# A change to a kernel

A Trainium2 kernel in Tile. Each change is traced through the code before it is run; then its result is given, and at the end why.

## The inputs

From the reference program:

~~~python
D_MODEL = 1024
BATCH = 1
SEQ = 2048
DEPTH = 1
MIX_WIDTH = D_MODEL
RWKV_WIDTH = MIX_WIDTH // 2
RWKV_HEAD_DIM = 64
RWKV_HEADS = RWKV_WIDTH // RWKV_HEAD_DIM
RWKV_DECAY_LORA = 64
RWKV_AAA_LORA = 64
RWKV_GATE_LORA = 128
RWKV_GN_EPS = 64e-5
GLA_WIDTH = MIX_WIDTH - RWKV_WIDTH
GLA_HEADS = 4
GLA_DV = GLA_WIDTH // GLA_HEADS
GLA_DK = GLA_DV // 2
GLA_KEY_WIDTH = GLA_HEADS * GLA_DK
GLA_GATE_LORA = 16
GLA_GATE_TEMP = 16.0
GLA_CHUNK = 64
CONV_WIDTH = 3
PLE_DIM = 256
D_FF = -(-8 * D_MODEL // (3 * 256)) * 256
NORM_EPS = 1e-6
RWKV_SPLITS = (RWKV_WIDTH, 2 * RWKV_WIDTH, 3 * RWKV_WIDTH,
               3 * RWKV_WIDTH + 2 * RWKV_DECAY_LORA,
               3 * RWKV_WIDTH + 2 * RWKV_DECAY_LORA + RWKV_AAA_LORA)
RWKV_IN_WIDTH = RWKV_SPLITS[-1] + RWKV_GATE_LORA
GLA_SPLITS = (2 * GLA_KEY_WIDTH + GLA_WIDTH, 2 * GLA_KEY_WIDTH + 2 * GLA_WIDTH)
GLA_IN_WIDTH = GLA_SPLITS[-1] + 2 * GLA_GATE_LORA
IN_WIDTH = RWKV_IN_WIDTH + GLA_IN_WIDTH
~~~

The reference program's inputs, by name, type and shape:

~~~text
x: float32 [1, 2048, 1024]
p: float32 [1, 1, 2048, 256]
norm_mix_pre: float32 [1, 1024]
norm_mix_post: float32 [1, 1024]
norm_ffn_pre: float32 [1, 1024]
norm_ffn_post: float32 [1, 1024]
norm_ple: float32 [1, 1024]
w_in: float32 [1, 1024, 3424]
rwkv_mu: float32 [1, 1856]
rwkv_w0: float32 [1, 2, 512]
rwkv_w_up: float32 [1, 2, 64, 512]
rwkv_a0: float32 [1, 512]
rwkv_a_up: float32 [1, 64, 512]
rwkv_g_up: float32 [1, 128, 512]
rwkv_k_k: float32 [1, 512]
rwkv_k_a: float32 [1, 512]
rwkv_r_k: float32 [1, 8, 64]
rwkv_ln_w: float32 [1, 512]
rwkv_ln_b: float32 [1, 512]
gla_conv: float32 [1, 3, 1, 1024]
gla_a_up: float32 [1, 2, 16, 256]
gla_a_b: float32 [1, 2, 256]
gla_norm: float32 [1, 128]
w_out: float32 [1, 1024, 1024]
ffn_gate: float32 [1, 1024, 2816]
ffn_up: float32 [1, 1024, 2816]
ffn_down: float32 [1, 2816, 1024]
ple_proj: float32 [1, 256, 1024]
ple_gate: float32 [1, 1024, 1024]
ple_gate_b: float32 [1, 1024]
~~~

## The kernel

This version passes the check below. Parts that the changes do not touch are left out, as marked.

~~~python
from contextlib import ExitStack
import concourse.bass as bass
import concourse.tile as tile
from concourse import mybir
from concourse.masks import make_identity
F32 = mybir.dt.float32
F32R = mybir.dt.float32r
U8 = mybir.dt.uint8
BF16 = mybir.dt.bfloat16
AF = mybir.ActivationFunctionType
ALU = mybir.AluOpType
PSUM = bass.MemoryType.PSUM
DRAM = bass.MemoryType.DRAM
T = 2048
D = 1024
KT = 8
NQ = 4
TQ = 512
XW = TQ + 2
NFT = 27
DFF = 2816
NFF = DFF // 128
KAPPA = 0.6065306597126334
EPS = 1e-6
GN_EPS = 64e-5
FT_W, FT_AL, FT_G = 0, 1, 2
def ft_rkv(i, p):
    return 3 + 4 * i + p
FT_Q, FT_K, FT_V, FT_GG = 15, 17, 19, 23
PV_MU = 0
PV_W0 = 15
PV_A0 = 23
PV_KK = 27
PV_KA = 31
PV_RK = 35
PV_LNW = 39
PV_LNB = 43
PV_CONV = 47
PV_AB = 71
PV_GN = 75
NPV = 76
class K:
    hp = 400
    order = "h p0 h p1 h p2 h p3".split(), "h h p0 h h p1 p2 p3".split()
def mm3(nc, out, ah, al, bh, bl, start, stop, **kw):
    nc.tensor.matmul(out, ah, bh, start=start, stop=False, **kw)
    nc.tensor.matmul(out, ah, bl, start=False, stop=False, **kw)
    nc.tensor.matmul(out, al, bh, start=False, stop=stop, **kw)
def setup(ctx, tc, k):
    nc = tc.nc
    c = ctx.enter_context(tc.tile_pool(name="const", bufs=1))
    k.const = c
    k.ident = c.tile([128, 128], F32, name="ident")
    make_identity(nc, k.ident)
    k.pv = c.tile([128, NPV], F32, name="pv")
    nc.sync.dma_start(k.pv, k.a["pv"])
    k.dT = c.tile([128, 4, 2, 32], F32, name="dT")
def col(k, i, n=1):
    return k.pv[:, i:i + n]
def phase_a(ctx, tc, k):
    nc = tc.nc
    V, S, G = nc.vector, nc.scalar, nc.gpsimd
    pool = lambda name, bufs=1, **kw: ctx.enter_context(tc.tile_pool(name=name, bufs=bufs, **kw))
# ... lines 64 to 70 left out
    ps = pool("psa", 3, space=PSUM)
# ... lines 72 to 74 left out
    mu1 = c.tile([128, 15], F32, name="mu1")
    V.tensor_scalar(mu1, col(k, PV_MU, 15), -1.0, 1.0, op0=ALU.mult, op1=ALU.add)
    muh = c.tile([128, 15], F32, name="muh")
    V.tensor_scalar(muh, col(k, PV_MU, 15), 0.5, None, op0=ALU.mult)
    w0h = c.tile([128, 8], F32, name="w0h")
    V.tensor_scalar(w0h, col(k, PV_W0, 8), 0.5, None, op0=ALU.mult)
    a0h = c.tile([128, 4], F32, name="a0h")
    V.tensor_scalar(a0h, col(k, PV_A0, 4), -0.5, None, op0=ALU.mult)
    kks = c.tile([128, 4], F32, name="kks")
    V.tensor_scalar(kks, col(k, PV_KK, 4), 0.7071067811865476, None, op0=ALU.mult)
    ka1 = c.tile([128, 4], F32, name="ka1")
    V.tensor_scalar(ka1, col(k, PV_KA, 4), -0.5, 1.0, op0=ALU.mult, op1=ALU.add)
    kah = c.tile([128, 4], F32, name="kah")
    V.tensor_scalar(kah, col(k, PV_KA, 4), -0.5, None, op0=ALU.mult)
    bo = c.tile([128, 128], F32, name="bo")
# ... lines 90 to 92 left out
    m64 = [c.tile([128, TQ], BF16, name=f"m64_{d}") for d in range(2)]
# ... lines 94 to 97 left out
    m128 = c.tile([128, TQ], BF16, name="m128")
# ... lines 99 to 102 left out
    sg16 = c.tile([128, 1], F32, name="sg16")
    V.memset(sg16[0:64], 0.0625)
    V.memset(sg16[64:128], -0.0625)
    nmix = c.tile([128, D], F32, name="nmix")
    nc.sync.dma_start(nmix, a["norm_mix_pre"].to_broadcast([128, D]))
    wup = c.tile([128, 512], F32, name="wup")
    nc.sync.dma_start(wup, a["w_up"])
    aup = c.tile([96, 512], F32, name="aup")
    nc.sync.dma_start(aup, a["a_up"])
    gup = c.tile([128, 512], F32, name="gup")
    nc.sync.dma_start(gup, a["g_up"])
    msk = c.tile([128, 8, 128], U8, name="msk")
    mf = pp.tile([128, TQ], F32, tag="u", bufs=2, name="mf")[:, :128]
    mg = pp.tile([128, TQ], F32, tag="u", bufs=2, name="mg")[:, :128]
    LV = [64, 32, 16, 8, 4, 2, 1]
    V.tensor_copy(msk[:, 7, :], k.ident)
    prev = None
    for li, n in enumerate([128] + LV):
# ... lines 121 to 126 left out
        if li > 0:
            d = pp.tile([128, TQ], F32, tag="s", bufs=2, name="mdiff")[:, :128]
# ... lines 129 to 131 left out
    kz = [c.tile([128, TQ], F32, name=f"kz{li}") for li in range(7)]
    for li in range(7):
        G.memset(kz[li], 0.0)
    SF = c.tile([64, 4, 128], F32, name="SF")
    V.memset(SF, 0.0)
    def weights(ft):
        wr = wp.tile([128, KT, 128], F32, tag="wr", name="wr")
        nc.sync.dma_start(wr, a["w_in"][ft])
        wh = wp.tile([128, KT, 128], F32R, tag="wh", name="wh")
        S.copy(wh, wr)
        wl = wp.tile([128, KT, 128], F32R, tag="wl", name="wl")
        G.tensor_sub(wl, wr, wh.bitcast(F32))
        return wh, wl
    def make_xn(q):
        t0 = q * TQ
        xh = xp.tile([128, KT, XW], F32R, tag="xh", bufs=k.xbufs, name="xh")
        xl = xp.tile([128, KT, XW], F32R, tag="xl", bufs=k.xbufs, name="xl")
        for i in range(5):
            n = 128 if i < 4 else 2
            xt = xp.tile([128, D], F32, tag="xt", bufs=2, name="xt")
# ... lines 152 to 160 left out
            st = xp.tile([128, 2], F32, tag="st", bufs=4, name="st")
            jk = zp.tile([128, D], BF16, tag="z", bufs=3, name="jk")
# ... lines 163 to 166 left out
            if i < 4:
                for g in range(2):
                    pt = ps.tile([128, 512], F32, tag="psz", name="pt")
# ... lines 170 to 175 left out
            else:
                pt = ps.tile([128, 512], F32, tag="psz", name="pt")
# ... lines 178 to 184 left out
    NB = [(0, 258), (258, 256)]
    def zmat(ft, x, tag="z", bufs=3):
        wh, wl = weights(ft)
        xh, xl = x
        z = zp.tile([128, XW], F32, tag=tag, bufs=bufs, name="z")
        for c0, n in NB:
            pz = ps.tile([128, 512], F32, tag="psz", name="pz")
            for j in range(KT):
                mm3(nc, pz[:, :n], wh[:, j], wl[:, j], xh[:, j, c0:c0 + n], xl[:, j, c0:c0 + n], j == 0, j == KT - 1)
            S.copy(z[:, c0:c0 + n], pz[:, :n])
        return z
    def mixed(z, i, out):
        s = pp.tile([128, TQ], F32, tag="s", bufs=2, name="s")
        G.tensor_add(s, z[:, 0:TQ], z[:, 2:TQ + 2])
        V.tensor_scalar(out, z[:, 1:TQ + 1], mu1[:, i:i + 1], None, op0=ALU.mult)
        V.scalar_tensor_tensor(out, s, muh[:, i:i + 1], out, op0=ALU.mult, op1=ALU.add)
        return out
    def tokmajor(f, dst, pool, tag):
        pt = pool.tile([128, 512], F32, tag=tag, name="pt")
        for j in range(4):
            nc.tensor.transpose(pt[:, 128 * j:128 * j + 128], f[:, 128 * j:128 * j + 128], k.ident)
        S.copy(dst, pt)
    def lora(q, x):
        tw = lp.tile([128, TQ], F32, tag="tw", name="tw")
        mixed(zmat(FT_W, x), 0, tw)
        S.activation(tw, tw, AF.Tanh)
        al = lp.tile([128, TQ], F32, tag="al", name="al")
        mixed(zmat(FT_AL, x), 1, al)
        sg = lp.tile([128, TQ], F32, tag="sg", name="sg")
        mixed(zmat(FT_G, x), 2, sg)
        S.activation(sg, sg, AF.Tanh, scale=0.5)
        V.tensor_scalar(sg, sg, 0.5, 0.5, op0=ALU.mult, op1=ALU.add)
        return tw, al, sg
    def rwkv_pair(q, p, x, lo):
# ... lines 219 to 221 left out
        t = lambda tag, bufs=1: pp.tile([128, TQ], F32, tag=tag, bufs=bufs, name=tag)
        cs = slice(p * 128, p * 128 + 128)
# ... lines 224 to 227 left out
        pg = ps2.tile([128, 512], F32, tag="ps2", name="pg")
# ... lines 229 to 239 left out
        pa = ps2.tile([128, 512], F32, tag="ps2", name="pa")
        nc.tensor.matmul(pa, aup[0:64, cs], al[0:64], start=True, stop=True)
        ta = t("ta")
        S.activation(ta, pa, AF.Tanh, bias=a0h[:, p:p + 1], scale=-0.5)
        sq = t("sq")
        S.activation(sq, kr, AF.Square, scale=col(k, PV_KK + p))
        pss = ps2.tile([128, 512], F32, tag="ps2", name="pss")
# ... lines 247 to 249 left out
        S.activation(sq, sq, AF.Exp, scale=-0.5)
# ... lines 251 to 261 left out
        V.scalar_tensor_tensor(rk[h0], r[h0], rks[h0], P1[h0], op0=ALU.mult, op1=ALU.mult)
        V.scalar_tensor_tensor(rk[h1], r[h1], rks[h1], P0[h1], op0=ALU.mult, op1=ALU.mult)
        pb = ps2.tile([128, 512], F32, tag="ps2", name="pb")
# ... lines 265 to 268 left out
        ch = lambda ap: ap.rearrange("p (c t) -> p c t", t=64)
        for d in range(2):
            pu = ps2.tile([128, 512], F32, tag="ps2", name="pu")
# ... lines 272 to 279 left out
            E = pp.tile([128, 8, 65], F32, tag="E", bufs=2, name="E")
# ... lines 281 to 285 left out
            st = pp.tile([128, 8, 2, 64], F32, tag="st", bufs=3, name="st")
# ... lines 287 to 289 left out
            st = pp.tile([128, 8, 2, 64], F32, tag="st", bufs=3, name="st")
# ... lines 291 to 293 left out
    def conv(z, i, out, eng):
        t = gp.tile([128, TQ], F32, tag="cv", bufs=1, name="cv")
        w = lambda j: col(k, PV_CONV + 8 * j + i)
        S.activation(t, z[:, 1:TQ + 1], AF.Identity, scale=w(1))
        V.scalar_tensor_tensor(t, z[:, 0:TQ], w(0), t, op0=ALU.mult, op1=ALU.add)
        V.scalar_tensor_tensor(t, z[:, 2:TQ + 2], w(2), t, op0=ALU.mult, op1=ALU.add)
        s = gp.tile([128, TQ], F32, tag="cs", bufs=2, name="cs")
        S.activation(s, t, AF.Tanh, scale=0.5)
        V.scalar_tensor_tensor(out, s, 1.0, t, op0=ALU.add, op1=ALU.mult)
    def gla(q, x, al):
        ts_ = slice(q * TQ, q * TQ + TQ)
        t = lambda tag, bufs=1, n=TQ: gp.tile([128, n], F32, tag=tag, bufs=bufs, name=tag)
        for i in range(2):
            ab = gp.tile([128, 2, TQ], F32, tag="ab", name="ab")
            bx = gp.tile([128, 2, TQ], F32, tag="bx", name="bx")
            for hh in range(2):
                h = 2 * i + hh
                pg = ps3.tile([128, 512], F32, tag="ps3", name="pgl")
# ... lines 312 to 345 left out
    def gla_head(q, h, b, q2, k2, vt):
        t = lambda tag, bufs=1: gp.tile([128, TQ], F32, tag=tag, bufs=bufs, name=tag)
        F_, B_ = slice(0, 64), slice(64, 128)
# ... lines 349 to 351 left out
        S.activation(qh, b, AF.Exp, scale=sg16)
# ... lines 353 to 357 left out
        S.activation(kh, kh, AF.Exp, scale=0.0625)
# ... lines 359 to 364 left out
        for li in (7, 0, 1, 2, 3, 4, 5, 6):
            pl = ps3.tile([128, 512], F32, tag="ps3", name="pl")
            if li == 7:
                lhs, rhs = k2, q2
            else:
# ... lines 370 to 376 left out
                G.tensor_sub(fv[:, :, n:2 * n], bv[:, :, n:2 * n], mid)
                S.activation(f, f, AF.Exp, scale=0.0625)
                rhs = t("qq", 2)
                G.tensor_mul(rhs, f, q2)
# ... lines 381 to 385 left out
            for j in range(4):
                js = slice(128 * j, 128 * j + 128)
                nc.tensor.matmul(pl[:, js], lhs[:, js], rhs[:, js], start=True, stop=True)
            mk = msk[:, li, :].unsqueeze(1).to_broadcast([128, 4, 128])
            if li == 7:
                V.tensor_tensor(w4(sc), w4(pl), mk7, op=ALU.mult)
            else:
                V.copy_predicated(w4(sc), mk, w4(pl))
        po = ps3.tile([128, 512], F32, tag="ps3", name="po")
        pi = ps3.tile([128, 512], F32, tag="ps3", name="pi")
        for j in range(4):
            js = slice(128 * j, 128 * j + 128)
            nc.tensor.matmul(pi[:, js], kt[:, js], vt[:, js], start=True, stop=True)
        ib = t("ot", 1)
        S.copy(ib[B_], pi[B_])
        nc.sync.dma_start(k.d["ib"][h, :, 4 * q:4 * q + 4], w4(ib)[B_])
        for j in range(4):
            js = slice(128 * j, 128 * j + 128)
            nc.tensor.matmul(po[:, js], sc[:, js], vt[:, js], start=True, stop=False)
            nc.tensor.matmul(po[:, js], qh[F_, js], SF[:, h, :], start=False, stop=True)
            V.scalar_tensor_tensor(SF[:, h, :], SF[:, h, :], k.dec[F_, h, 4 * q + j:4 * q + j + 1], pi[F_, js], op0=ALU.mult, op1=ALU.add)
        ot = t("ot", 1)
        S.activation(ot, po, AF.Copy, scale=1.0 / 64.0)
        nc.sync.dma_start(k.d["o"][q * TQ:q * TQ + TQ, 128 * h:128 * h + 128].rearrange("(j p) f -> p j f", p=128), w4(ot))
    mk7 = k.ident.unsqueeze(1).to_broadcast([128, 4, 128])
    x = make_xn(0)
    for q in range(NQ):
        lo = lora(q, x)
        gg = gla(q, x, lo[1])
        for ev in k.order[q == NQ - 1]:
            if ev[0] == "h":
                next(gg, None)
            elif ev[0] == "p":
                pr = rwkv_pair(q, int(ev[1]), x, lo)
                next(pr)
                if ev[1] == "3" and q + 1 < NQ:
                    xn = make_xn(q + 1)
                next(pr, None)
        if q + 1 < NQ:
            x = xn
def phase_b(ctx, tc, k):
    nc = tc.nc
    V, S, G = nc.vector, nc.scalar, nc.gpsimd
    pool = lambda name, bufs=1, **kw: ctx.enter_context(tc.tile_pool(name=name, bufs=bufs, **kw))
# ... lines 430 to 432 left out
    np_ = pool("nb", 1)
    sp = pool("sb", 2)
    yp = pool("yb", 1)
    ps = pool("psc", 3, space=PSUM)
    psq = pool("psq", 1, space=PSUM)
    psg = pool("psg", 2, space=PSUM)
    psf = pool("psf", 1, space=PSUM)
    mask = []
    for d in range(2):
        m = c.tile([128, 2, 64], F32, name=f"gm{d}")
        V.memset(m, 1.0)
        sgn = 1 if d == 0 else -1
        for hh in range(2):
            for b, op in ((0, ALU.is_gt), (1, ALU.is_ge)):
                v = m[64 * hh:64 * hh + 64, b, :]
                G.affine_select(v, v, pattern=[[sgn, 64]], compare_op=op, fill=0.0, base=0, channel_multiplier=-sgn)
        mask.append(m)
    k.sbt = c.tile([128, 4, 128], F32, name="sbt")
    i64 = c.tile([128, 64], F32, name="i64")
    V.tensor_copy(i64[0:64], k.ident[0:64, 0:64])
    V.tensor_copy(i64[64:128], k.ident[64:128, 64:128])
    NW = 2
    wpi = []
    for i in range(NW):
        w = c.tile([128, 2, 4, 128], F32, name=f"wpi{i}")
        V.memset(w, 0.0)
        V.tensor_copy(w[64:128, 0, :, 64:128], i64[64:128].unsqueeze(1).to_broadcast([64, 4, 64]))
        V.tensor_copy(w[0:64, 1, :, 0:64], i64[0:64].unsqueeze(1).to_broadcast([64, 4, 64]))
        wpi.append(w)
    ubd = [c.tile([128, 16, 128], F32, name=f"ubd{i}") for i in range(2)]
    for u in ubd:
        G.memset(u, 0.0)
    HR = [slice(0, 64), slice(64, 128)]
    adt = []
    for i in range(2):
        ad = c.tile([128, 4, 2, 64], F32, name=f"ad{i}")
        for h in range(2):
            V.tensor_copy(ad[HR[h], :, h, :], i64[HR[h]].unsqueeze(1).to_broadcast([64, 4, 64]))
        adt.append(ad)
    wi = ai = 0
    rows = lambda h, b: slice(64 * h + 32 * b, 64 * h + 32 * b + 32)
    cA, cJ = (2, 3), (0, 5)
    orders = (range(4), range(3, -1, -1))
    def grams(p, d):
        lst = np_.tile([128, 32, 32], F32, tag="lst", name="lst")
        X = {}
        for gi in orders[d]:
            cs = slice(8 * gi, 8 * gi + 8)
            ar = ip.tile([128, 8, 2, 64], F32, tag="ar", name="ar")
            nc.sync.dma_start(ar, k.d["ar"][p, d, :, cs])
            bk = ip.tile([128, 8, 2, 64], F32, tag="bk", name="bk")
            nc.sync.dma_start(bk, k.d["bk"][p, d, :, cs])
            x = xp.tile([128, 8, 6, 64], F32, tag="x", name="x")
            X[gi] = x
            for c4 in range(2):
                sl = slice(4 * c4, 4 * c4 + 4)
                for h in range(2):
                    pg = psg.tile([128, 4, 2, 64], F32, tag="psg", name="pg")
                    for j in range(4):
                        nc.tensor.matmul(pg[:, j], bk[HR[h], 4 * c4 + j], ar[HR[h], 4 * c4 + j], start=True, stop=True)
                    o = x[:, sl, 2:0:-1, :] if h == 0 else x[:, sl, 3:5, :]
                    V.tensor_tensor(o, pg, mask[d].unsqueeze(1).to_broadcast([128, 4, 2, 64]), op=ALU.mult)
                pt = psg.tile([128, 4, 2, 64], F32, tag="psg", name="pt")
                for j in range(4):
                    nc.tensor.transpose(pt[:, j], bk[:, 4 * c4 + j], k.ident)
                for h in range(2):
                    S.copy(x[:, sl, cJ[h], :], pt[:, :, h, :])
            for h in range(2):
                for b in range(2):
                    S.copy(lst[rows(h, b), cs, :], x[rows(h, b), :, cA[h], 32 * b:32 * b + 32])
        return X, lst
    def inverse(p, d, X, lst):
        L = np_.tile([128, 32, 32], F32, tag="L", name="L")
        V.transpose(L, lst.rearrange("p c t -> p t c"))
        U = np_.tile([128, 32, 32], F32, tag="U", name="U")
        V.tensor_copy(U, L)
        tmp = np_.tile([128, 256], F32, tag="tmp", name="tmp")
        E = k.sube
        for s in range(1, 31):
            n = 31 - s
            tv = tmp[:, :n * s].rearrange("p (t u) -> p t u", u=s)
            if d == 0:
                lc, ur, uo = L[:, s + 1:32, s:s + 1], U[:, s:s + 1, 0:s], U[:, s + 1:32, 0:s]
            else:
                q = 31 - s
                lc, ur, uo = L[:, 0:q, q:q + 1], U[:, q:q + 1, q + 1:32], U[:, 0:q, q + 1:32]
            E.tensor_tensor(tv, lc.to_broadcast([128, n, s]), ur.to_broadcast([128, n, s]), op=ALU.mult)
            E.tensor_tensor(uo, uo, tv, op=ALU.add)
        V.memset(U.rearrange("p t s -> p (t s)")[:, 0:1024:33], 1.0)
        return U
    def inverse2(p, d, X, U):
        f, g = (0, 1) if d == 0 else (1, 0)
        ut = np_.tile([128, 32, 32], F32, tag="ut", name="ut")
        V.transpose(ut.rearrange("p c t -> p t c"), U)
        un = np_.tile([128, 32, 32], F32, tag="L", name="un")
        V.transpose(un.rearrange("p c s -> p s c"), U.rearrange("p t s -> p s t"))
        qs = np_.tile([128, 32, 32], F32, tag="U", name="qs")
        for half in range(2):
            hs = slice(16 * half, 16 * half + 16)
            pq = psq.tile([128, 16, 32], F32, tag="psq", name="pq")
            for cc in range(16):
                ch = 16 * half + cc
                for h in range(2):
                    nc.tensor.matmul(pq[rows(h, g), cc], X[ch // 8][rows(h, f), ch % 8, cA[h], 32 * g:32 * g + 32], un[rows(h, f), ch], start=True, stop=True)
            for h in range(2):
                S.copy(qs[rows(h, g), hs], pq[rows(h, g)])
        return ut, qs
    def inverse3(d, half, ut, qs):
        f, g = (0, 1) if d == 0 else (1, 0)
        c0 = 16 * (half ^ d)
        hs = slice(c0, c0 + 16)
        ub = ubd[half]
        pq = psq.tile([128, 16, 32], F32, tag="psq", name="pq2")
        for cc in range(16):
            for h in range(2):
                nc.tensor.matmul(pq[rows(h, f), cc], qs[rows(h, g), c0 + cc], ut[rows(h, g), c0 + cc], start=True, stop=True)
        for h in range(2):
            for b in range(2):
                S.copy(ub[rows(h, b), :, 64 * h + 32 * b:64 * h + 32 * b + 32], ut[rows(h, b), hs])
            S.copy(ub[rows(h, f), :, 64 * h + 32 * g:64 * h + 32 * g + 32], pq[rows(h, f)])
            G.memset(ub[rows(h, g), :, 64 * h + 32 * f:64 * h + 32 * f + 32], 0.0)
    def vgroup(p, cs):
        sv = sp.tile([128, 2, 8, 64], F32, tag="sv", bufs=3, name="sv")
        nc.sync.dma_start(sv[64:128, 0], k.d["v"][2 * p, :, cs])
        nc.sync.dma_start(sv[0:64, 1], k.d["v"][2 * p + 1, :, cs])
        return sv
    def chain(p, d, X, yacc, hook, fill):
        nonlocal wi, ai
        order = list(orders[d])
        gs = lambda gi: slice(8 * gi, 8 * gi + 8)
        SV = {order[0]: vgroup(p, gs(order[0]))}
        first = 0 if d == 0 else 7
        for h in range(2):
            V.memset(SV[order[0]][HR[h], h, first], 0.0)
        for n, gi in enumerate(order):
            cs = gs(gi)
            x = X[gi]
            ub = ubd[n // 2]
            if n == 2:
                hook()
            if n < 3:
                SV[order[n + 1]] = vgroup(p, gs(order[n + 1]))
            for h in range(2):
                nc.sync.dma_start(x[HR[h], :, cA[h], :], k.d["ar"][p, d, HR[h], cs, 0, :])
            pf = [psf.tile([128, 8, 64], F32, tag=f"pf{h}", name="pf") for h in range(2)]
            for c4 in (range(2) if d == 0 else range(1, -1, -1)):
                ad = adt[ai % 2]
                ai += 1
                for h in range(2):
                    nc.sync.dma_start(ad[HR[h], :, 1 - h, :], k.d["ar"][p, d, HR[h], 8 * gi + 4 * c4:8 * gi + 4 * c4 + 4, 1, :])
                pt = ps.tile([128, 4, 128], F32, tag="ps", name="pt1")
                for j in range(4):
                    nc.tensor.transpose(pt[:, j], x[:, 4 * c4 + j, 2:4, :], k.ident)
                t1 = sp.tile([128, 4, 128], F32, tag="t1", name="t1")
                S.copy(t1, pt)
                pw = ps.tile([128, 4, 128], F32, tag="ps", name="pw")
                for j in range(4):
                    nc.tensor.matmul(pw[:, j], ub[:, 8 * (gi % 2) + 4 * c4 + j], t1[:, j], start=True, stop=True)
                w = wpi[wi % NW]
                wi += 1
                for h in range(2):
                    S.copy(w[HR[h], h], pw[HR[h]])
                H = []
                for h in range(2):
                    ph = ps.tile([128, 4, 128], F32, tag="ps", name="ph")
                    for j in range(4):
                        nc.tensor.matmul(ph[:, j], w[:, h, j], x[:, 4 * c4 + j, 4 * h:4 * h + 2, :], start=True, stop=True)
                    Ht = sp.tile([128, 4, 128], F32, tag=f"H{h}", name="Ht")
                    V.tensor_tensor(Ht[HR[h]], ph[HR[h]], ad[HR[h]].rearrange("p c b t -> p c (b t)"), op=ALU.add)
                    S.copy(Ht[HR[1 - h]], ph[HR[1 - h]])
                    H.append(Ht)
                for j in (range(4) if d == 0 else range(3, -1, -1)):
                    ch = 8 * gi + 4 * c4 + j
                    nx = ch + 1 if d == 0 else ch - 1
                    with tc.high_priority(k.hp):
                        for h in range(2):
                            nc.tensor.matmul(pf[h][:, 4 * c4 + j], H[h][:, j], SV[gi][:, h, ch % 8], start=True, stop=True)
                            if 0 <= nx < 32:
                                dc = k.dT[HR[h], p, d, ch:ch + 1]
                                if h == 0:
                                    V.tensor_scalar(SV[nx // 8][HR[h], h, nx % 8], pf[h][HR[h], 4 * c4 + j], dc, None, op0=ALU.mult)
                                else:
                                    S.activation(SV[nx // 8][HR[h], h, nx % 8], pf[h][HR[h], 4 * c4 + j], AF.Copy, scale=dc)
            for h in range(2):
                r = HR[1 - h]
                if d == 0:
                    S.copy(yacc[r, cs], pf[h][r])
                else:
                    V.tensor_tensor(yacc[r, cs], yacc[r, cs], pf[h][r], op=ALU.add)
            if d == 1:
                if todo:
                    todo.pop()()
                todo.append(groupnorm(p, gi, yacc))
            if fill:
                fill.pop(0)()
    def groupnorm(p, gi, yacc):
        cs = slice(8 * gi, 8 * gi + 8)
        y = yacc[:, cs]
        st = yp.tile([128, 8, 3], F32, tag="gst", bufs=2, name="gst")
        V.tensor_reduce(st[:, :, 0], y, axis=mybir.AxisListType.X, op=ALU.add)
        V.tensor_scalar(st[:, :, 0], st[:, :, 0], 1.0 / 64, None, op0=ALU.mult)
        V.tensor_tensor(y, y, st[:, :, 0:1].to_broadcast([128, 8, 64]), op=ALU.subtract)
        sq = psq.tile([128, 8, 64], F32, tag="psq", name="sq")
        S.activation(sq, y, AF.Square)
        V.tensor_reduce(st[:, :, 1], sq, axis=mybir.AxisListType.X, op=ALU.add)
        V.tensor_scalar(st[:, :, 1], st[:, :, 1], 1.0 / 64, GN_EPS, op0=ALU.mult, op1=ALU.add)
        G.tensor_tensor(st[:, :, 2], st[:, :, 1], k.mhalf.to_broadcast([128, 8]), op=ALU.pow)
        rs = st[:, :, 2:3].to_broadcast([128, 8, 64])
        if p % 2 == 0:
            V.tensor_tensor(y, y, rs, op=ALU.mult)
            nc.sync.dma_start(k.d["yn"][p // 2, :, cs], y)
            return lambda: None
        pp = p // 2
        yn = yp.tile([128, 8, 2, 64], F32, tag="yn", bufs=1, name="yn")
        nc.sync.dma_start(yn[:, :, 0], k.d["yn"][pp, :, cs])
        V.tensor_tensor(yn[:, :, 1], y, rs, op=ALU.mult)
        c0 = 512 * gi
        bg = []
        for h in range(2):
            bv = ip.tile([128, 512], F32, tag="bvl", name="bvl")
            gg = ip.tile([128, 512], F32, tag="ggl", name="ggl")
            for u in range(2):
                hd = 4 * pp + 2 * u + h
                nc.sync.dma_start(bv[HR[u]], k.d["bv"][64 * hd:64 * hd + 64, c0:c0 + 512])
                nc.sync.dma_start(gg[HR[u]], k.d["g"][64 * hd:64 * hd + 64, c0:c0 + 512])
            bg.append((bv, gg))
        return lambda: features(pp, yn, bg, c0)
    def features(pp, yn, bg, c0):
        v4 = lambda ap: ap.rearrange("p (j t) -> p j t", t=64)
        for b in range(2):
            pt = ps.tile([128, 4, 2, 64], F32, tag="ps", name="pty")
            for j in range(4):
                nc.tensor.transpose(pt[:, j], yn[:, 4 * b + j], k.ident)
            for h in range(2):
                v = v4(bg[h][0][:, 256 * b:256 * b + 256])
                V.scalar_tensor_tensor(v, pt[:, :, 1 - h, :], col(k, PV_LNW + 2 * pp + h), v, op0=ALU.mult, op1=ALU.add)
        for h in range(2):
            bv, gg = bg[h]
            V.scalar_tensor_tensor(bv, bv, col(k, PV_LNB + 2 * pp + h), gg, op0=ALU.add, op1=ALU.mult)
            nc.sync.dma_start(k.d["y"][2 * pp + h, :, c0:c0 + 512], bv)
    units = [(p, d) for p in range(4) for d in range(2)]
    todo = []
    gr = [grams(*units[0]), grams(*units[1])]
    fill = gla_tail(k, yp, ip, psq)
    for _ in range(4):
        fill.pop(0)()
    uq = inverse2(*units[0], gr[0][0], inverse(*units[0], *gr[0]))
    inverse3(0, 0, *uq)
    inverse3(0, 1, *uq)
    for i, (p, d) in enumerate(units):
        X = gr[i][0]
        more = i + 1 < len(units)
        if more:
            U = inverse(*units[i + 1], *gr[i + 1])
        if d == 0:
            yacc = yp.tile([128, 32, 64], F32, tag="yacc", name="yacc")
        def hook():
            nonlocal uq
            if more:
                uq = inverse2(*units[i + 1], gr[i + 1][0], U)
                inverse3(units[i + 1][1], 0, *uq)
        chain(p, d, X, yacc, hook, fill)
        if more:
            inverse3(units[i + 1][1], 1, *uq)
        if todo:
            todo.pop()()
        if i + 2 < len(units):
            gr.append(grams(*units[i + 2]))
def gla_tail(k, yp, ip, ps):
    nc = k.nc
    V, S, G = nc.vector, nc.scalar, nc.gpsimd
    B_ = slice(64, 128)
    state = [None] * 4
    def step(q, h):
        qi = yp.tile([128, 2, 512], F32, tag="yn", name="qi")
        nc.sync.dma_start(qi[B_, 0], k.d["qb"][h, :, q * TQ:q * TQ + TQ])
        nc.sync.dma_start(qi[B_, 1].rearrange("p (j f) -> p j f", j=4), k.d["ib"][h, :, 4 * q:4 * q + 4])
        o = ip.tile([128, 4, 128], F32, tag="bvl", name="ol")
        nc.sync.dma_start(o, k.d["o"][q * TQ:q * TQ + TQ, 128 * h:128 * h + 128].rearrange("(j p) f -> p j f", p=128))
        sg = ip.tile([128, 512], F32, tag="ggl", name="sgl")
        nc.sync.dma_start(sg, k.d["sg"][128 * h:128 * h + 128, q * TQ:q * TQ + TQ])
        po = ps.tile([128, 4, 128], F32, tag="psq", name="po")
        s = k.sbt[B_, h]
        if q == NQ - 1:
            V.memset(s, 0.0)
        for j in range(3, -1, -1):
            js = slice(128 * j, 128 * j + 128)
            nc.tensor.matmul(po[:, j], qi[B_, 0, js], s, start=True, stop=True)
            V.scalar_tensor_tensor(s, s, k.dec[B_, h, 4 * q + j:4 * q + j + 1], qi[B_, 1, js], op0=ALU.mult, op1=ALU.add)
        V.scalar_tensor_tensor(o, po, 1.0 / 64, o, op0=ALU.mult, op1=ALU.add)
        st = yp.tile([128, 8], F32, tag="stt", bufs=2, name="stt")
        for j in range(4):
            S.activation(po[:, j], o[:, j], AF.Square, accum_out=st[:, j:j + 1])
        V.tensor_scalar(st[:, 0:4], st[:, 0:4], 1.0 / 128, EPS, op0=ALU.mult, op1=ALU.add)
        G.tensor_tensor(st[:, 4:8], st[:, 0:4], k.mhalf.to_broadcast([128, 4]), op=ALU.pow)
        V.tensor_tensor(o, o, st[:, 4:8].unsqueeze(2).to_broadcast([128, 4, 128]), op=ALU.mult)
        def late():
            pt = ps.tile([128, 4, 128], F32, tag="psq", name="pto")
            for j in range(4):
                nc.tensor.transpose(pt[:, j], o[:, j], k.ident)
            V.scalar_tensor_tensor(sg, pt.rearrange("p j t -> p (j t)"), k.gnh, sg, op0=ALU.mult, op1=ALU.mult)
            nc.sync.dma_start(k.d["y"][4 + h, :, q * TQ:q * TQ + TQ], sg)
        return late
    lag = []
    def run(q, h):
        if q is not None:
            lag.append(step(q, h))
        if len(lag) > (q is not None):
            lag.pop(0)()
    seq = [(q, h) for q in range(NQ - 1, -1, -1) for h in range(4)] + [(None, None)]
    return [(lambda a: lambda: run(*a))(a) for a in seq]
def split(k, nc, pool, src, shape, tag, raw_tag, bufs=None, raw_bufs=None, lo=None):
    raw = pool.tile(shape, F32, tag=raw_tag, bufs=raw_bufs, name="raw")
    nc.sync.dma_start(raw, src)
    hi = pool.tile(shape, F32R, tag=tag + "h", bufs=bufs, name="whi")
    nc.scalar.copy(hi, raw)
    l = pool.tile(shape, F32R, tag=tag + "l", bufs=bufs, name="wlo")
    (lo or nc.gpsimd).tensor_sub(l, raw, hi.bitcast(F32))
    return hi, l
def rms_scale(k, nc, pool, src, n, tag):
    S, V, G = nc.scalar, nc.vector, nc.gpsimd
    st = pool.tile([128, 4], F32, tag=tag, bufs=4, name="rst")
    jk = pool.tile([128, 1024], BF16, tag="jk", bufs=1, name="jk")
    for i, s in enumerate(src):
        S.activation(jk[:, :s.shape[-1]], s, AF.Square, accum_out=st[:, i:i + 1])
    if len(src) == 2:
        V.tensor_add(st[:, 0:1], st[:, 0:1], st[:, 1:2])
    V.tensor_scalar(st[:, 2:3], st[:, 0:1], 1.0 / n, EPS, op0=ALU.mult, op1=ALU.add)
    G.tensor_tensor(st[:, 3:4], st[:, 2:3], k.mhalf, op=ALU.pow)
    return st[:, 3:4]
def transposed_split(k, nc, ps, src, kts, hi, lo, sl):
    for g in range(0, kts, 4):
        n = min(4, kts - g)
        pt = ps.tile([128, 512], F32, tag="pst", bufs=2, name="ptr")
        for j in range(n):
            nc.tensor.transpose(pt[:, 128 * j:128 * j + 128], src[:, 128 * (g + j):128 * (g + j) + 128], k.ident)
        pv = pt[:, :128 * n].rearrange("p (j t) -> p j t", t=128)
        nc.scalar.copy(hi[:, g:g + n, sl], pv)
        nc.vector.tensor_sub(lo[:, g:g + n, sl], pv, hi[:, g:g + n, sl].bitcast(F32))
def hnorm(k, nc, pool, ps, h, nffn, hh, hl, sl):
    r = rms_scale(k, nc, pool, [h], D, "hst")
    hn = pool.tile([128, D], F32, tag="hn", bufs=1, name="hn")
    nc.vector.scalar_tensor_tensor(hn, h, r, nffn, op0=ALU.mult, op1=ALU.mult)
    transposed_split(k, nc, ps, hn, KT, hh, hl, sl)
TB = 1024
def phase_c(ctx, tc, k):
    nc = tc.nc
    V, S, G = nc.vector, nc.scalar, nc.gpsimd
    a = k.a
    big = ctx.enter_context(tc.tile_pool(name="big", bufs=1))
    cp = ctx.enter_context(tc.tile_pool(name="cc", bufs=1))
    bc = lambda pool, n: (lambda t: (nc.sync.dma_start(t, a[n].to_broadcast([128, D])), t)[1])(pool.tile([128, D], F32, name=n))
    nffn = bc(cp, "norm_ffn_pre")
    def big_pair():
        return [big.tile([128, KT, TB], F32R, tag=t, name=t) for t in ("bh", "bl")]
    hT = big_pair()
    ps = ctx.enter_context(tc.tile_pool(name="psC", bufs=4, space=PSUM))
    def rows_split(src, n, hi, lo, stage, eng):
        for j in range(n):
            raw = stage()
            nc.sync.dma_start(raw, src[j])
            S.copy(hi[:, j], raw)
            eng.tensor_sub(lo[:, j], raw, hi[:, j].bitcast(F32))
    with ExitStack() as c2:
        w = c2.enter_context(tc.tile_pool(name="wo", bufs=1))
        p = c2.enter_context(tc.tile_pool(name="c1", bufs=2))
        npost = bc(w, "norm_mix_post")
        woh = w.tile([128, KT, D], F32R, name="woh")
        wol = w.tile([128, KT, D], F32R, name="wol")
        rows_split(a["w_out"], KT, woh, wol, lambda: p.tile([128, D], F32, tag="xr", bufs=3, name="wraw"), V)
        late = None
        for i in range(T // 128):
            t0 = 128 * i
            yr = p.tile([128, KT, 128], F32, tag="yr", bufs=3, name="yr")
            nc.sync.dma_start(yr, k.d["y"][:, :, t0:t0 + 128].rearrange("k p t -> p k t"))
            yh = p.tile([128, KT, 128], F32R, tag="yh", name="yh")
            S.copy(yh, yr)
            yl = p.tile([128, KT, 128], F32R, tag="yl", name="yl")
            G.tensor_sub(yl, yr, yh.bitcast(F32))
            pyo = [ps.tile([128, 512], F32, tag="ps", name="pyo") for _ in range(2)]
# ... lines 813 to 818 left out
            h = p.tile([128, D], F32, tag="h", name="h")
            x = p.tile([128, D], F32, tag="xr", bufs=3, name="xr")
# ... lines 821 to 830 left out
    with ExitStack() as c2:
        wp = c2.enter_context(tc.tile_pool(name="wf", bufs=3))
        hp = c2.enter_context(tc.tile_pool(name="hf", bufs=4))
        ap = c2.enter_context(tc.tile_pool(name="af", bufs=1))
        p = c2.enter_context(tc.tile_pool(name="c2", bufs=2))
        npost = bc(ap, "norm_ffn_post")
        nt = TB // 128
        GF = 2
        NG = NFF // GF
        def gate_up(fg, hT):
            hid = []
            for f in range(GF * fg, GF * fg + GF):
                gh, gl = split(k, nc, wp, a["ffn_gate"][f], [128, KT, 128], "w", "wr")
                uh, ul = split(k, nc, wp, a["ffn_up"][f], [128, KT, 128], "w", "wr")
                hh = hp.tile([128, TB], F32R, tag="hh", name="hh")
                hl = hp.tile([128, TB], F32R, tag="hl", name="hl")
                for b in range(TB // 512):
                    bs = slice(512 * b, 512 * b + 512)
                    pg = ps.tile([128, 512], F32, tag="ps", name="pg")
                    for j in range(KT):
                        mm3(nc, pg, gh[:, j], gl[:, j], hT[0][:, j, bs], hT[1][:, j, bs], j == 0, j == KT - 1)
                    pu = ps.tile([128, 512], F32, tag="ps", name="pu")
                    for j in range(KT):
                        mm3(nc, pu, uh[:, j], ul[:, j], hT[0][:, j, bs], hT[1][:, j, bs], j == 0, j == KT - 1)
                    sl = p.tile([128, 512], F32, tag="sl", name="sl")
# ... lines 856 to 861 left out
        def down(fg, hid, acc):
            wd = [split(k, nc, wp, a["ffn_down"][f], [128, D], "d", "wr", bufs=2) for f in range(GF * fg, GF * fg + GF)]
            for i in range(nt):
                is_ = slice(128 * i, 128 * i + 128)
                for c in range(2):
                    cs = slice(512 * c, 512 * c + 512)
                    pd = ps.tile([128, 512], F32, tag="psd", bufs=2, name="pd")
# ... lines 869 to 874 left out
        def close(blk, acc):
            for i in range(nt):
                t0 = blk * TB + 128 * i
                h = p.tile([128, D], F32, tag="h", bufs=1, name="h")
                nc.sync.dma_start(h, k.d["h"][t0:t0 + 128])
                r = rms_scale(k, nc, p, [acc[:, i]], D, "fst")
                o = p.tile([128, D], F32, tag="hn", bufs=1, name="o")
                V.scalar_tensor_tensor(o, acc[:, i], r, npost, op0=ALU.mult, op1=ALU.mult)
                V.tensor_add(o, o, h)
                nc.sync.dma_start(k.d["h2"][t0:t0 + 128], o)
        for blk in range(T // TB):
            acc = ap.tile([128, nt, D], F32, tag="acc", name="acc")
# ... lines 887 to 894 left out
            if blk == 0:
                for i in range(nt):
                    t0 = TB + 128 * i
                    h = p.tile([128, D], F32, tag="h", bufs=1, name="h")
                    nc.sync.dma_start(h, k.d["h"][t0:t0 + 128])
                    hnorm(k, nc, p, ps, h, nffn, hT[0], hT[1], slice(128 * i, 128 * i + 128))
            else:
                rows_split(a["ple_gate"], KT, hT[0], hT[1], lambda: wp.tile([128, D], F32, tag="wr", name="wraw"), G)
# ... lines 903 to 905 left out
    with ExitStack() as c2:
        w = c2.enter_context(tc.tile_pool(name="wl", bufs=1))
        p = c2.enter_context(tc.tile_pool(name="c3", bufs=2))
# ... lines 909 to 911 left out
        wph = w.tile([128, 2, D], F32R, name="wph")
        wpl = w.tile([128, 2, D], F32R, name="wpl")
        rows_split(a["ple_proj"], 2, wph, wpl, lambda: p.tile([128, D], F32, tag="wraw", bufs=2, name="wraw"), G)
        def load(i):
            t0 = 128 * i
            h = p.tile([128, D], F32, tag="h", bufs=4, name="h")
            nc.sync.dma_start(h, k.d["h2"][t0:t0 + 128])
            pe = p.tile([128, 256], F32, tag="pe", name="pe")
            nc.sync.dma_start(pe, a["p"][t0:t0 + 128])
            hh = p.tile([128, KT, 128], F32R, tag="hh", bufs=3, name="hh")
            hl = p.tile([128, KT, 128], F32R, tag="hl", bufs=3, name="hl")
            transposed_split(k, nc, ps, h, KT, hh, hl, slice(0, 128))
            eh = p.tile([128, 2, 128], F32R, tag="eh", bufs=3, name="eh")
            el = p.tile([128, 2, 128], F32R, tag="el", bufs=3, name="el")
            transposed_split(k, nc, ps, pe, 2, eh, el, slice(0, 128))
            return h, hh, hl, eh, el
        nx = load(0)
        for i in range(T // 128):
# ... lines 930 to 933 left out
            ge = p.tile([128, D], F32, tag="ge", name="ge")
            for c in range(2):
                cs = slice(512 * c, 512 * c + 512)
                pg = ps.tile([128, 512], F32, tag="ps", name="pg")
                for j in range(KT):
                    mm3(nc, pg, hh[:, j], hl[:, j], wgh[:, j, cs], wgl[:, j, cs], j == 0, j == KT - 1)
                pe_ = ps.tile([128, 512], F32, tag="psd", bufs=2, name="pe_")
# ... lines 941 to 949 left out
def consts(tc, k):
    nc = k.nc = tc.nc
    k.mhalf = k.const.tile([128, 1], F32, name="mhalf")
    nc.vector.memset(k.mhalf, -0.5)
    k.one = k.const.tile([128, 1], F32, name="one")
    nc.vector.memset(k.one, 1.0)
    k.gnh = k.const.tile([128, 1], F32, name="gnh")
    nc.vector.tensor_scalar(k.gnh, col(k, PV_GN), 0.5, None, op0=ALU.mult)
    k.dec = k.const.tile([128, 4, 16], F32, name="dec")
DR = {
# ... lines 960 to 962 left out
def host_layout(I):
    import numpy as np
    f = lambda n: np.asarray(I[n])[0]
    A = {}
# ... lines 967 to 1004 left out
def body(tc, k):
    with ExitStack() as ctx:
        setup(ctx, tc, k)
        consts(tc, k)
        dp = ctx.enter_context(tc.tile_pool(name="dram", bufs=1, space=DRAM))
        k.d = {n: dp.tile(list(s), F32, name="d_" + n) for n, s in DR.items()}
# ... lines 1011 to 1017 left out
def kernel(**inputs):
# ... lines 1019 to 1021 left out
    A = host_layout(inputs)
    nc = _bacc.Bacc("TRN2", target_bir_lowering=False, num_devices=1)
    k = K()
    k.a = {n: nc.dram_tensor("in_" + n, v.shape, mybir.dt.from_np(v.dtype), kind="ExternalInput").ap() for n, v in A.items()}
    k.out = nc.dram_tensor("out_0", (T, D), F32, kind="ExternalOutput").ap()
# ... lines 1027 to 1031 left out
~~~

## The check

Each version is built for the chip and then run in the instruction-level simulator with its race detector on. The run must end, and the outputs must be finite and agree with the reference within bounds. A version can fail by a data race, a semaphore race, a deadlock, NaN or inf, wrong values, a read of memory that it has not written, or a refusal by the build. The simulator fills memory that was never written with NaN and refuses most reads of bytes that still belong to an earlier tile. Tile gives a tile its slot at its first write; tiles of one tag take their slots in the order in which the code first writes them, while other ready work may be reordered; a deadlock over slots is found when the kernel is built.

## Change 1, to the kernel above

~~~diff
--- before.py
+++ after.py
@@ -476,6 +476,7 @@
     def grams(p, d):
         lst = np_.tile([128, 32, 32], F32, tag="lst", name="lst")
         X = {}
+        yield X, lst
         for gi in orders[d]:
             cs = slice(8 * gi, 8 * gi + 8)
             ar = ip.tile([128, 8, 2, 64], F32, tag="ar", name="ar")
@@ -500,7 +501,7 @@
             for h in range(2):
                 for b in range(2):
                     S.copy(lst[rows(h, b), cs, :], x[rows(h, b), :, cA[h], 32 * b:32 * b + 32])
-        return X, lst
+            yield
     def inverse(p, d, X, lst):
         L = np_.tile([128, 32, 32], F32, tag="L", name="L")
         V.transpose(L, lst.rearrange("p c t -> p t c"))
@@ -556,73 +557,80 @@
         nc.sync.dma_start(sv[64:128, 0], k.d["v"][2 * p, :, cs])
         nc.sync.dma_start(sv[0:64, 1], k.d["v"][2 * p + 1, :, cs])
         return sv
-    def chain(p, d, X, yacc, hook, fill):
+    class Unit:
+        pass
+    gs = lambda gi: slice(8 * gi, 8 * gi + 8)
+    def prod(u, s):
         nonlocal wi, ai
-        order = list(orders[d])
-        gs = lambda gi: slice(8 * gi, 8 * gi + 8)
-        SV = {order[0]: vgroup(p, gs(order[0]))}
-        first = 0 if d == 0 else 7
+        p, d = u.p, u.d
+        n, gi = s // 2, u.order[s // 2]
+        c4 = (s % 2) ^ d
+        x = u.X[gi]
+        ub = ubd[n // 2]
+        if s % 2 == 0:
+            u.SV[gi] = vgroup(p, gs(gi))
+            if n == 0:
+                for h in range(2):
+                    V.memset(u.SV[gi][HR[h], h, 7 * d], 0.0)
+            for h in range(2):
+                nc.sync.dma_start(x[HR[h], :, cA[h], :], k.d["ar"][p, d, HR[h], gs(gi), 0, :])
+        ad = adt[ai % 2]
+        ai += 1
         for h in range(2):
-            V.memset(SV[order[0]][HR[h], h, first], 0.0)
-        for n, gi in enumerate(order):
-            cs = gs(gi)
-            x = X[gi]
-            ub = ubd[n // 2]
-            if n == 2:
-                hook()
-            if n < 3:
-                SV[order[n + 1]] = vgroup(p, gs(order[n + 1]))
-            for h in range(2):
-                nc.sync.dma_start(x[HR[h], :, cA[h], :], k.d["ar"][p, d, HR[h], cs, 0, :])
-            pf = [psf.tile([128, 8, 64], F32, tag=f"pf{h}", name="pf") for h in range(2)]
-            for c4 in (range(2) if d == 0 else range(1, -1, -1)):
-                ad = adt[ai % 2]
-                ai += 1
+            nc.sync.dma_start(ad[HR[h], :, 1 - h, :], k.d["ar"][p, d, HR[h], 8 * gi + 4 * c4:8 * gi + 4 * c4 + 4, 1, :])
+        pt = ps.tile([128, 4, 128], F32, tag="ps", name="pt1")
+        for j in range(4):
+            nc.tensor.transpose(pt[:, j], x[:, 4 * c4 + j, 2:4, :], k.ident)
+        t1 = sp.tile([128, 4, 128], F32, tag="t1", name="t1")
+        S.copy(t1, pt)
+        pw = ps.tile([128, 4, 128], F32, tag="ps", name="pw")
+        for j in range(4):
+            nc.tensor.matmul(pw[:, j], ub[:, 8 * (gi % 2) + 4 * c4 + j], t1[:, j], start=True, stop=True)
+        w = wpi[wi % NW]
+        wi += 1
+        for h in range(2):
+            S.copy(w[HR[h], h], pw[HR[h]])
+        u.H[s] = []
+        for h in range(2):
+            ph = ps.tile([128, 4, 128], F32, tag="ps", name="ph")
+            for j in range(4):
+                nc.tensor.matmul(ph[:, j], w[:, h, j], x[:, 4 * c4 + j, 4 * h:4 * h + 2, :], start=True, stop=True)
+            Ht = sp.tile([128, 4, 128], F32, tag=f"H{h}", name="Ht")
+            V.tensor_tensor(Ht[HR[h]], ph[HR[h]], ad[HR[h]].rearrange("p c b t -> p c (b t)"), op=ALU.add)
+            S.copy(Ht[HR[1 - h]], ph[HR[1 - h]])
+            u.H[s].append(Ht)
+    def fin(u, s):
+        p, d, SV = u.p, u.d, u.SV
+        gi = u.order[s // 2]
+        cs = gs(gi)
+        c4 = (s % 2) ^ d
+        if s % 2 == 0:
+            u.pf = [psf.tile([128, 8, 64], F32, tag=f"pf{h}", name="pf") for h in range(2)]
+        pf, H = u.pf, u.H.pop(s)
+        with tc.high_priority(k.hp):
+            for j in (range(4) if d == 0 else range(3, -1, -1)):
+                ch = 8 * gi + 4 * c4 + j
+                nx = ch + 1 if d == 0 else ch - 1
                 for h in range(2):
-                    nc.sync.dma_start(ad[HR[h], :, 1 - h, :], k.d["ar"][p, d, HR[h], 8 * gi + 4 * c4:8 * gi + 4 * c4 + 4, 1, :])
-                pt = ps.tile([128, 4, 128], F32, tag="ps", name="pt1")
-                for j in range(4):
-                    nc.tensor.transpose(pt[:, j], x[:, 4 * c4 + j, 2:4, :], k.ident)
-                t1 = sp.tile([128, 4, 128], F32, tag="t1", name="t1")
-                S.copy(t1, pt)
-                pw = ps.tile([128, 4, 128], F32, tag="ps", name="pw")
-                for j in range(4):
-                    nc.tensor.matmul(pw[:, j], ub[:, 8 * (gi % 2) + 4 * c4 + j], t1[:, j], start=True, stop=True)
-                w = wpi[wi % NW]
-                wi += 1
+                    nc.tensor.matmul(pf[h][:, 4 * c4 + j], H[h][:, j], SV[gi][:, h, ch % 8], start=True, stop=True)
+                    if 0 <= nx < 32:
+                        dc = k.dT[HR[h], p, d, ch:ch + 1]
+                        if h == 0:
+                            V.tensor_scalar(SV[nx // 8][HR[h], h, nx % 8], pf[h][HR[h], 4 * c4 + j], dc, None, op0=ALU.mult)
+                        else:
+                            S.activation(SV[nx // 8][HR[h], h, nx % 8], pf[h][HR[h], 4 * c4 + j], AF.Copy, scale=dc)
+            if s % 2 == 1:
                 for h in range(2):
-                    S.copy(w[HR[h], h], pw[HR[h]])
-                H = []
-                for h in range(2):
-                    ph = ps.tile([128, 4, 128], F32, tag="ps", name="ph")
-                    for j in range(4):
-                        nc.tensor.matmul(ph[:, j], w[:, h, j], x[:, 4 * c4 + j, 4 * h:4 * h + 2, :], start=True, stop=True)
-                    Ht = sp.tile([128, 4, 128], F32, tag=f"H{h}", name="Ht")
-                    V.tensor_tensor(Ht[HR[h]], ph[HR[h]], ad[HR[h]].rearrange("p c b t -> p c (b t)"), op=ALU.add)
-                    S.copy(Ht[HR[1 - h]], ph[HR[1 - h]])
-                    H.append(Ht)
-                for j in (range(4) if d == 0 else range(3, -1, -1)):
-                    ch = 8 * gi + 4 * c4 + j
-                    nx = ch + 1 if d == 0 else ch - 1
-                    with tc.high_priority(k.hp):
-                        for h in range(2):
-                            nc.tensor.matmul(pf[h][:, 4 * c4 + j], H[h][:, j], SV[gi][:, h, ch % 8], start=True, stop=True)
-                            if 0 <= nx < 32:
-                                dc = k.dT[HR[h], p, d, ch:ch + 1]
-                                if h == 0:
-                                    V.tensor_scalar(SV[nx // 8][HR[h], h, nx % 8], pf[h][HR[h], 4 * c4 + j], dc, None, op0=ALU.mult)
-                                else:
-                                    S.activation(SV[nx // 8][HR[h], h, nx % 8], pf[h][HR[h], 4 * c4 + j], AF.Copy, scale=dc)
-            for h in range(2):
-                r = HR[1 - h]
-                if d == 0:
-                    S.copy(yacc[r, cs], pf[h][r])
-                else:
-                    V.tensor_tensor(yacc[r, cs], yacc[r, cs], pf[h][r], op=ALU.add)
+                    r = HR[1 - h]
+                    if d == 0:
+                        S.copy(u.yacc[r, cs], pf[h][r])
+                    else:
+                        V.tensor_tensor(u.yacc[r, cs], u.yacc[r, cs], pf[h][r], op=ALU.add)
+        if s % 2 == 1:
             if d == 1:
                 if todo:
                     todo.pop()()
-                todo.append(groupnorm(p, gi, yacc))
+                todo.append(groupnorm(p, gi, u.yacc))
             if fill:
                 fill.pop(0)()
     def groupnorm(p, gi, yacc):
@@ -660,7 +668,7 @@
     def features(pp, yn, bg, c0):
         v4 = lambda ap: ap.rearrange("p (j t) -> p j t", t=64)
         for b in range(2):
-            pt = ps.tile([128, 4, 2, 64], F32, tag="ps", name="pty")
+            pt = psq.tile([128, 4, 2, 64], F32, tag="psq", name="pty")
             for j in range(4):
                 nc.tensor.transpose(pt[:, j], yn[:, 4 * b + j], k.ident)
             for h in range(2):
@@ -670,34 +678,55 @@
             bv, gg = bg[h]
             V.scalar_tensor_tensor(bv, bv, col(k, PV_LNB + 2 * pp + h), gg, op0=ALU.add, op1=ALU.mult)
             nc.sync.dma_start(k.d["y"][2 * pp + h, :, c0:c0 + 512], bv)
-    units = [(p, d) for p in range(4) for d in range(2)]
+    units = []
+    for p in range(4):
+        for d in range(2):
+            u = Unit()
+            u.p, u.d, u.order, u.SV, u.H = p, d, list(orders[d]), {}, {}
+            u.gr = grams(p, d)
+            units.append(u)
+    def gram(i):
+        u = units[i]
+        if not hasattr(u, "X"):
+            u.X, u.lst = next(u.gr)
+        next(u.gr)
     todo = []
-    gr = [grams(*units[0]), grams(*units[1])]
     fill = gla_tail(k, yp, ip, psq)
+    for i in range(2):
+        for _ in range(4):
+            gram(i)
+        if i == 0:
+            u = units[0]
+            u.U = inverse(u.p, u.d, u.X, u.lst)
     for _ in range(4):
         fill.pop(0)()
-    uq = inverse2(*units[0], gr[0][0], inverse(*units[0], *gr[0]))
-    inverse3(0, 0, *uq)
-    inverse3(0, 1, *uq)
-    for i, (p, d) in enumerate(units):
-        X = gr[i][0]
-        more = i + 1 < len(units)
-        if more:
-            U = inverse(*units[i + 1], *gr[i + 1])
-        if d == 0:
-            yacc = yp.tile([128, 32, 64], F32, tag="yacc", name="yacc")
-        def hook():
-            nonlocal uq
-            if more:
-                uq = inverse2(*units[i + 1], gr[i + 1][0], U)
-                inverse3(units[i + 1][1], 0, *uq)
-        chain(p, d, X, yacc, hook, fill)
-        if more:
-            inverse3(units[i + 1][1], 1, *uq)
-        if todo:
-            todo.pop()()
-        if i + 2 < len(units):
-            gr.append(grams(*units[i + 2]))
+    u.uq = inverse2(u.p, u.d, u.X, u.U)
+    inverse3(0, 0, *u.uq)
+    inverse3(0, 1, *u.uq)
+    steps = [(i, s) for i in range(len(units)) for s in range(8)]
+    for m in range(len(steps) + 1):
+        if m < len(steps):
+            i, s = steps[m]
+            u = units[i]
+            nu = units[i + 1] if i + 1 < len(units) else None
+            if s == 0:
+                u.yacc = yp.tile([128, 32, 64], F32, tag="yacc", name="yacc") if u.d == 0 else units[i - 1].yacc
+                if nu:
+                    nu.U = inverse(nu.p, nu.d, nu.X, nu.lst)
+            prod(u, s)
+        if m > 0:
+            i, s = steps[m - 1]
+            u = units[i]
+            fin(u, s)
+            if nu and s == 3:
+                nu.uq = inverse2(nu.p, nu.d, nu.X, nu.U)
+                inverse3(nu.d, 0, *nu.uq)
+            if nu and s == 6:
+                inverse3(nu.d, 1, *nu.uq)
+            if s % 2 == 1 and i + 2 < len(units):
+                gram(i + 2)
+    if todo:
+        todo.pop()()
 def gla_tail(k, yp, ip, ps):
     nc = k.nc
     V, S, G = nc.vector, nc.scalar, nc.gpsimd
~~~

### Trace

1. Hunks in order.
- `grams` becomes a generator. It yields `X, lst` first, then yields after each of four groups. It touches tags `lst` (one slot in `nb`), `ar`, `bk`, `x` and PSUM tag `psg`.
- `chain` is split into `prod(u, s)` and `fin(u, s)`, with s = 0..7 per unit. `prod` touches `sv`, `adt`, `wpi`, `ubd`, `t1`, `H0`/`H1` and PSUM tag `ps`. `fin` touches `pf0`/`pf1`, `SV`, `yacc`, `todo` and `fill`.
- `features` moves `pty` from pool `ps` to the single-slot pool `psq`.
- The driver becomes a loop over m = 0..64. At each m it runs `prod` of step m, then `fin` of step m-1. `inverse`, `inverse2`, `inverse3` and `gram` are placed at chosen values of s.

2. Generator counts. The first `gram(i)` takes `X, lst` from the first yield, and `next(u.gr)` then runs group one. Three further calls run groups two to four, each ending at the trailing `yield`. Four calls never exhaust the generator. `X` is a dict filled in place, so the early handover is sound once the four calls are made.

3. Prologue. For i = 0, four `gram(0)` calls write all of unit 0's `lst` (columns 24..31 come last for d = 0), and then `inverse` reads it. Four `gram(1)` calls follow, whose writes wait for the one `lst` slot, freed by unit 0's `V.transpose(L, ...)`. `u` stays units[0], so `inverse2` and both `inverse3` calls use unit 0. The prologue closes.

4. Steady loop, m = 0: steps[0] = (0,0), nu = units[1]. `nu.U = inverse(nu.p, nu.d, nu.X, nu.lst)` reads unit 1's `lst`, which has all four groups. `prod(0,0)` follows and there is no `fin`.
m = 1: `prod(0,1)`, `fin(0,0)`; s = 0 is even, so no `gram`.
m = 2: `prod(0,2)`, `fin(0,1)`, then `gram(2)`, its first call. This takes `lst` after unit 1's transpose has read it, and an `x` slot whose oldest user is unit 0's group 0, last read by `prod(0,1)`. Neither wait is circular.

5. `ubd` reuse. `prod` reads `ubd[0]` for s = 0..3 and `ubd[1]` for s = 4..7. `inverse3(nu.d, 0, ...)` runs after `fin(0,3)` at m = 4, when `prod(0,3)` and `prod(0,4)` are already in the code. `inverse3(nu.d, 1, ...)` runs after `fin(0,6)` at m = 7, behind `prod(0,7)`. No reader of the old half remains. `prod(1,0)` at m = 8 comes after both writes.

6. Is `nu` stale in the second half of the body? It belongs to steps[m], while `u, i, s` are reassigned from steps[m-1]. For s = 3 and s = 6, steps[m] has s = 4 and s = 7 in the same unit, so `nu` is right. At m = 64 it is None from unit 7. No fault there.

7. When is unit 2's `lst` complete? `gram(i + 2)` with i = 0 runs at s = 1, 3, 5, 7, where s belongs to steps[m-1]; that is m = 2, 4, 6, 8. Body of m = 8: steps[8] = (1,0), nu = units[2], s == 0. The first block runs `nu.U = inverse(nu.p, nu.d, nu.X, nu.lst)` before the `if m > 0` block. The fourth `gram(2)` stands only after `fin(0,7)` in that second block, so at the call only three groups have been emitted.

8. Which bytes are missing? Unit 2 is (p=1, d=0), with `orders[0]` = 0,1,2,3. The writes `S.copy(lst[rows(h, b), cs, :], ...)` have covered cs = 0:8, 8:16 and 16:24. `lst[:, 24:32, :]` has no write under this tile. In `inverse`, `V.transpose(L, lst.rearrange("p c t -> p t c"))` reads the entire [128, 32, 32] tile. Those 8 x 32 x 4 = 1024 bytes per partition were last written under unit 1's `lst` tile, in the same single slot.

9. Could the scheduler place the fourth group before the transpose? Dependencies follow code order: a later write to bytes already read becomes write-after-read, so it is kept after the transpose. No schedule fills the columns first. The old driver called `gr.append(grams(*units[i + 2]))` to completion at the end of turn i, ahead of `inverse` in turn i + 1; the lag of one step between `prod` and `fin` removed that order.
The same shortfall recurs at m = 16, 24 and on to 48. For d = 1 units the missing group is 0, columns 0:8.

10. Does something stop the build earlier? H tiles: at m, `prod` writes the pair for s while the pair for s-1 is pending. `sp` has two slots, and the pair from m-2 was consumed by `fin` at m-1. `sv` has three slots; `prod(u,2)` makes the second `SV` entry at m = 2, before `fin(u,1)` writes into it. PSUM sums to ps 3 + psq 1 + psg 2 + psf 2 = 8 banks, as before.

11. `psq` with `pty`: each `pt` in `features` is written by transposes and read by two `V.scalar_tensor_tensor` before the next use. `groupnorm`'s `sq`, `gla_tail`'s `po` and `pto`, and the `pq` tiles are likewise finished before the next first write.
Tag `yn` (one slot) is shared with `qi`. `fill` has 17 entries; 4 go in the prologue, 12 in units 0..2, and the last one, run(None, None), at unit 3's first group pair. That one only runs `late`, with no `qi`, so no `qi` waits behind an unread `yn`. The last `features` of unit 3 now waits until unit 5's first odd step; unit 4 and the even p = 2 take no `yn` slot. No cycle appears.

12. `yacc`: `tile()` for unit 2 comes at m = 8, before `fin(1,7)` at m = 16 in no sense matters; to correct the numbers, unit 2 starts at m = 16, so step 7's m = 8 is unit 1's start with nu = units[2], as stated. Unit 2's `yacc` is called at m = 16, and unit 1's last `groupnorm` is emitted later in that body. Its first write is in `fin(2,1)` at m = 18, so the slot passes on cleanly.
The bufs of `ip` and `xp` are in left-out lines. The old prologue already made eight `x` tiles, so likely at least eight slots exist.

13. Weighing. The only fault found is certain on every schedule: at m = 8 the transpose for unit 2 reads 8 of 32 chunks of `lst` that its own tile has not written and that still carry unit 1's data. Had the read been let through, U for those chunks would be wrong, but the refusal of such a read comes before any output comparison. No earlier deadlock or refusal shows in the printed lines. The forecast is a read of bytes that belong to an earlier tile.

Verdict before the run: it reads memory that it has not written, or goes out of bounds (chance of passing: 3 in 100).

### Result

The version read memory that it had not written, or went out of bounds.

~~~text
RuntimeError: Attempt to read data for sbuf tensor lst_12773 (id: 1560) accessed memory that's potentially conflicting with
  - lst_12059 (line 477, 
~~~

## Trying a fix

Step 7 found this: `lst_12773` fits unit 2's tile at m = 8, one fourth group short, and the conflicting `lst_12059` (line 477) fits unit 1's. The message is cut after it. A repair must emit `inverse` behind the fourth `gram`, at every unit boundary.

~~~diff
--- before.py
+++ after.py
@@ -712,6 +712,4 @@
             if s == 0:
                 u.yacc = yp.tile([128, 32, 64], F32, tag="yacc", name="yacc") if u.d == 0 else units[i - 1].yacc
-                if nu:
-                    nu.U = inverse(nu.p, nu.d, nu.X, nu.lst)
             prod(u, s)
         if m > 0:
@@ -726,4 +724,6 @@
             if s % 2 == 1 and i + 2 < len(units):
                 gram(i + 2)
+        if nu and m % 8 == 0:
+            nu.U = inverse(nu.p, nu.d, nu.X, nu.lst)
     if todo:
         todo.pop()()
~~~

At m = 8, 16, up to 48, `inverse` now follows the fourth `gram`; at m = 0 the prologue has filled `lst`. The first `inverse2` needing the result stands at m = 4 of the unit, and the next `lst` tile at m = 10. Slots `L`, `U` and `ut` are past `inverse3` at s = 6. No tile is added. The remaining risk is a hidden race from the pipelining itself, which the first fault may have masked, or a slot deadlock from the new place of `inverse`. Chance of passing: 85 in 100.

The patched version passed the check.

The pass confirms that emitting `inverse` behind the fourth `gram` cures the fault, that no race lay hidden behind it in the check, and that the new place of `inverse` brings no slot deadlock; the patched version was not run on a chip. The pipeline of `prod` and `fin` stays whole. What it gives up is the early place in the code: `inverse` now follows `prod` and `fin` of its turn. At m = 0, where there is no `fin` and the tile was already full, it follows `prod` as well.

## Why change 1 failed

The rule that decides the case is the check's refusal to read bytes that still belong to an earlier tile. Before the change, `grams(*units[i + 2])` ran to completion at the end of a turn, ahead of the next turn's `inverse`. By the code, a chip would be harmed too: eight chunks of U would come from another unit's Gram data (not run).

The trace in hindsight. Steps 7 to 9 decided it. Recounted: `gram(2)` at m = 2, 4, 6, 8; 8 x 32 x 4 = 1024 bytes; repeats up to m = 48; 17 `fill` entries as 4 + 12 + 1; all agree. Step 12 opens with false words, "comes at m = 8"; unit 2's `yacc` is called at m = 16, as the same step then says. The slot count of `x` in steps 4 and 12 rests on left-out lines, supported only by the old prologue's eight live tiles. The failing run shows that the build got through; the patched version's pass bears out what steps 10 and 11 found about slots and deadlock, for this check.

To carry over. When a producer is cut into a generator and the consumer loop gains a one-step lag, count at each unit boundary how many pieces have been emitted, in code order, before the call that reads the whole tile.
